# A change to a kernel

A Trainium2 kernel in Tile. Each change is traced through the code before it is run; then its result is given, and at the end why.

## The inputs

From the reference program:

~~~python
D_MODEL = 1024
BATCH = 1
SEQ = 256
DEPTH = 2
D_MIX = D_MODEL
HEAD_DIM = 64
N_FOX_HEADS = 4
N_GMLP_GROUPS = 4
N_NSA_HEADS = 4
N_NSA_KV = 1
N_POOL_GROUPS = 4
W_FOX = N_FOX_HEADS * HEAD_DIM
W_GMLP = N_GMLP_GROUPS * HEAD_DIM
W_NSA = N_NSA_HEADS * HEAD_DIM
W_POOL = N_POOL_GROUPS * HEAD_DIM
W_NSA_KV = N_NSA_KV * HEAD_DIM
IN_SPLITS = (W_FOX, W_FOX, W_FOX, N_FOX_HEADS, W_GMLP, W_GMLP, W_NSA, W_NSA_KV, W_NSA_KV, W_NSA_KV, W_NSA_KV, W_NSA_KV, W_NSA_KV, 3 * N_NSA_HEADS, W_POOL)
N_IN = 3 * W_FOX + N_FOX_HEADS + 2 * W_GMLP + W_NSA + 6 * W_NSA_KV + 3 * N_NSA_HEADS + W_POOL
D_FF = 2816
ROPE_THETA = 500000.0
ROPE_DIM = HEAD_DIM // 4
Q_BLOCK = 128
NSA_Q_BLOCK = 64
GMLP_CHUNK = 128
CMP_LEN = 32
CMP_STRIDE = 16
CMP_HIDDEN = 256
SEL_LEN = 64
SEL_TOP = 16
WINDOW = 512
POOL_SIZES = (2, 4, 8, 16)
FFN_RES_WEIGHT = 0.5
EPS = 1e-6
NEG_INF = -1e30
SEL_FORCE = 1e3
kernel_name = 'hybrid_fox_gmlp_nsa_pool_macaron'
F32 = jnp.float32
~~~

The reference program's inputs, by name, type and shape:

~~~text
x: float32 [1, 256, 1024]
ffn1_norm: float32 [2, 1024]
ffn1_w1: float32 [2, 1024, 2816]
ffn1_w3: float32 [2, 1024, 2816]
ffn1_w2: float32 [2, 2816, 1024]
mix_norm: float32 [2, 1024]
w_in: float32 [2, 1024, 2192]
w_out: float32 [2, 1024, 1024]
fox_f_bias: float32 [2, 4]
fox_q_norm: float32 [2, 64]
fox_k_norm: float32 [2, 64]
gmlp_v_norm: float32 [2, 256]
gmlp_w_s: float32 [2, 4, 128, 128]
gmlp_b_s: float32 [2, 4, 128]
nsa_q_norm: float32 [2, 64]
nsa_kc_norm: float32 [2, 64]
nsa_ks_norm: float32 [2, 64]
nsa_kw_norm: float32 [2, 64]
nsa_cmp_pos_k: float32 [2, 32, 64]
nsa_cmp_k_w1: float32 [2, 2048, 256]
nsa_cmp_k_w2: float32 [2, 256, 64]
nsa_cmp_pos_v: float32 [2, 32, 64]
nsa_cmp_v_w1: float32 [2, 2048, 256]
nsa_cmp_v_w2: float32 [2, 256, 64]
nsa_gate_bias: float32 [2, 12]
pool_w: float32 [2, 4, 64, 64]
pool_scale: float32 [2, 256]
ffn2_norm: float32 [2, 1024]
ffn2_w1: float32 [2, 1024, 2816]
ffn2_w3: float32 [2, 1024, 2816]
ffn2_w2: float32 [2, 2816, 1024]
~~~

## The kernel

This version passes the check below.

~~~python
from types import SimpleNamespace
import numpy as np
import concourse.bass as bass
import concourse.tile as tile
from concourse import mybir
from concourse._compat import with_exitstack
F32 = mybir.dt.float32
F32R = mybir.dt.float32r
AF = mybir.ActivationFunctionType
ALU = mybir.AluOpType
AX = mybir.AxisListType
PSUM = bass.MemoryType.PSUM
L = 2
T = 256
D = 1024
DFF = 2816
NM = DFF // 128
EPS = 1e-6
NEG = -1e30
NC = 15
_COLS = {}
_o = 0
for _n, _w in (("fq", 256), ("fk", 256), ("fv", 256), ("ff", 4), ("gu", 256), ("gv", 256), ("nq", 256),
               ("kc", 64), ("vc", 64), ("ks", 64), ("vs", 64), ("kw", 64), ("vw", 64), ("ng", 12), ("pz", 256)):
    _COLS[_n] = (_o, _w)
    _o += _w
NIN = _o
_GROUPS = {"A": ("kc", "vc", "gv"), "B": ("nq", "ks", "kw"), "D": ("fv", "vs", "vw", "ff", "ng"), "C": ("fq", "fk")}
_GW = {g: sum(_COLS[n][1] for n in ns) for g, ns in _GROUPS.items()}
_KORD = (2, 3, 6, 7, 4, 5, 0, 1)
def _offsets(items):
    at, o = {}, 0
    for n, w in items:
        at[n] = (o, w)
        o += w
    return at, o
_PAR, _NPAR = _offsets((("mix_g", 8), ("ffn2_g", 8), ("fgq", 1), ("fgk", 1), ("ngain", 384),
                        ("gvn", 256), ("bs", 256), ("bias16", 16), ("pos", 32), ("pscale", 2), ("kcn", 64),
                        ("cw2", 256), ("wsT", 512), ("pw", 256)))
_CON, _NCON = _offsets((("mask", 256),
                        ("rope", 64), ("crope", 32), ("cmask", 32), ("crow", 2), ("eighth", 14),
                        ("band", 1088), ("stack", 16)))
@with_exitstack
def tile_macaron(ctx, tc, xT, g0, const0, consts, params, w13, w2, wA, wB, wD, wC, wE, wcmp, wo, out):
    nc = tc.nc
    def pool(name, bufs, **kw):
        return ctx.enter_context(tc.tile_pool(name=name, bufs=bufs, **kw))
    const = pool("const", 1)
    raws = pool("raw", 3)
    spl = pool("spl", 4)
    tp = pool("tp", 15)
    wk = pool("wk", 2)
    at = pool("at", 6)
    w1p = pool("w1p", 1)
    s2p = pool("s2p", 15)
    pa = pool("pa", 4, space=PSUM)
    ph = pool("ph", 4, space=PSUM)
    def bank_a():
        a = pa.tile([128, 512], F32)
        return a
    def bank_h():
        h = ph.tile([128, 512], F32)
        return h
    def s2():
        s = s2p.tile([128, 512], F32)
        return s
    def halves(s):
        return s.rearrange("p (a n) -> p a n", a=2)
    def split(src, n, pieces=1, between=None, cuts=4):
        h = spl.tile([128, 2048], F32R)
        lo = spl.tile([128, 2048], F32R)
        r = raws.tile([128, 2048], F32)
        for q in range(pieces):
            if between is not None:
                between(q)
            c = slice(n * q // pieces, n * (q + 1) // pieces)
            nc.sync.dma_start(r[:, c], src[:, c])
            for i in range(q * cuts // pieces, (q + 1) * cuts // pieces):
                c = slice(n * i // cuts, n * (i + 1) // cuts)
                nc.scalar.activation(h[:, c], r[:, c], AF.Copy)
                nc.vector.tensor_tensor(lo[:, c], r[:, c], h[:, c].bitcast(F32), op=ALU.subtract)
        return h[:, :n], lo[:, :n]
    def split_scaled(src, scale, n=T):
        th = tp.tile([128, n], F32R)
        tl = tp.tile([128, n], F32R)
        if scale is None:
            nc.scalar.activation(th, src, AF.Copy)
            nc.vector.tensor_tensor(tl, src, th.bitcast(F32), op=ALU.subtract)
        else:
            nc.scalar.activation(th, src, AF.Copy, scale=scale)
            nc.vector.scalar_tensor_tensor(tl, src, scale, th.bitcast(F32), op0=ALU.mult, op1=ALU.subtract)
        return th, tl
    def mm3(o, wgt, mov, start, stop):
        nc.tensor.matmul(o, wgt[0], mov[0], start=start, stop=False)
        nc.tensor.matmul(o, wgt[0], mov[1], start=False, stop=False)
        nc.tensor.matmul(o, wgt[1], mov[0], start=False, stop=stop)
    nc.scalar.preload_act_table_set("silu_and_others")
    g0t = const.tile([128, 8 * L], F32)
    nc.sync.dma_start(g0t, g0)
    x = const.tile([128, 8, T], F32)
    c0t = const.tile([128, 384], F32)
    cst = const.tile([128, _NCON], F32)
    ident, tri1 = c0t[:, 0:128], c0t[:, 128:384]
    tri, ones = tri1[:, 0:128], tri1[:, 128:256]
    def C(name, p=128):
        o, w = _CON[name]
        return cst[0:p, o:o + w]
    mhalf = const.tile([128, 16], F32)
    nc.vector.memset(mhalf, -0.5)
    mask = C("mask")
    nkz = const.tile([128, 2, 2, 256], F32)
    fkz = const.tile([128, 2, 2, 256], F32)
    kcz = const.tile([128, 2, 16], F32)
    vbd = const.tile([128, 2, 128], F32)
    pcm = const.tile([128, 8, 32], F32)
    for tl0 in (nkz, fkz, kcz, vbd, pcm):
        nc.gpsimd.memset(tl0, 0.0)
    rope = C("rope").rearrange("p (a t c) -> p a t c", a=2, t=2)
    def inv_rms(ss, n, width, p=128):
        ms = wk.tile([128, 16], F32)
        nc.gpsimd.tensor_scalar(ms[:p, :width], ss, 1.0 / n, EPS, op0=ALU.mult, op1=ALU.add)
        iv = wk.tile([128, 16], F32)
        nc.gpsimd.tensor_tensor(iv[:p, :width], ms[:p, :width], mhalf[:p, :width], op=ALU.pow)
        return iv[:p, :width]
    class Norm:
        def __init__(self, gain, on_pool=False):
            self.gain, self.xs, self.sq, self.on_pool = gain, [], [], on_pool
        def chunk(self, k):
            self.xs.append(split_scaled(x[:, k, :], self.gain[:, k:k + 1]))
            if k % 2:
                j = s2()
                xk = x[:, k - 1:k + 1, :].rearrange("p a n -> p (a n)")
                if self.on_pool:
                    nc.gpsimd.tensor_tensor(j, xk, xk, op=ALU.mult)
                else:
                    nc.scalar.activation(j, xk, AF.Square)
                self.sq.append(j)
            if k % 4 == 3:
                b, a = self.sq.pop(), self.sq.pop()
                nc.gpsimd.tensor_tensor(a, a, b, op=ALU.add)
                self.sq.append(a)
        def rstd(self):
            a, b = self.sq
            nc.gpsimd.tensor_tensor(a, a, b, op=ALU.add)
            nc.gpsimd.tensor_tensor(a[:, 0:T], a[:, 0:T], a[:, T:2 * T], op=ALU.add)
            p = bank_h()
            for t in range(2):
                nc.tensor.matmul(p[:, t:t + 1], a[:, 128 * t:128 * t + 128], ones[:, 0:1], start=True, stop=True)
            ms = wk.tile([128, 2], F32)
            nc.vector.tensor_scalar(ms, p[:, 0:2], 1.0 / D, EPS, op0=ALU.mult, op1=ALU.add)
            rs = wk.tile([128, 2], F32)
            nc.gpsimd.tensor_tensor(rs, ms, mhalf[:, 0:2], op=ALU.pow)
            return rs
    def finish(k, acc, factor, norm):
        nc.vector.scalar_tensor_tensor(x[:, k, :], acc, factor, x[:, k, :], op0=ALU.mult, op1=ALU.add)
        if norm is not None:
            norm.chunk(k)
        else:
            nc.sync.dma_start(out[:, k, :], x[:, k, :])
    def bcast_rows(rstd):
        p = bank_h()
        for t in range(2):
            nc.tensor.transpose(p[:, 128 * t:128 * t + 128], rstd[:, t:t + 1].to_broadcast([128, 128]), ident)
        rb = wk.tile([128, T], F32)
        nc.vector.tensor_copy(rb, p[:, :T])
        return rb
    def ffn(l, f, norm, gain, at_step):
        accs = [halves(bank_a()) for _ in range(4)]
        hid, w2s = {}, {}
        st = {}
        def up(m, mid=None):
            if norm is None and m == 0:
                st["norm"] = Norm(g0t, True)
                def between(q):
                    nc.sync.dma_start(x[:, 2 * q:2 * q + 2, :], xT[:, 2 * q:2 * q + 2, :])
                    for k in (2 * q, 2 * q + 1):
                        st["norm"].chunk(k)
                h, lo = split(w13[l, f, m], 2048, 4, between)
            else:
                st.setdefault("norm", norm)
                h, lo = split(w13[l, f, m], 2048, 2 if m == 1 and norm is None else 1, cuts=4 if m < 3 else 2)
            if m % 2:
                w2s[m // 2] = split(w2[l, f, m // 2], 2048, cuts=4 if m < 3 else 2)
            for fn in at_step.get(m, ()):
                fn()
            hv = h.rearrange("p (k j f) -> p k j f", k=8, j=2)
            lv = lo.rearrange("p (k j f) -> p k j f", k=8, j=2)
            p = halves(bank_h())
            st[m] = p
            for k in range(8):
                if k == 4 and mid is not None:
                    mid()
                for j in range(2):
                    mm3(p[:, j, :], (hv[:, k, j, :], lv[:, k, j, :]), st["norm"].xs[k],
                        k == 0 and j == 0, k == 7 and j == 1)
        def act(m):
            hr = halves(s2())
            nc.vector.tensor_tensor(hr, st[m], st["rb"].unsqueeze(1).to_broadcast([128, 2, T]), op=ALU.mult)
            gt = hr[:, 0, :]
            nc.scalar.activation(gt, gt, AF.Silu)
            nc.vector.tensor_tensor(gt, gt, hr[:, 1, :], op=ALU.mult)
            hid[m] = split_scaled(gt, None)
        def down(m, half):
            h, lo = w2s[m // 2]
            for c in range(4 * half, 4 * half + 4):
                s = slice(D * (m % 2) + 128 * c, D * (m % 2) + 128 * c + 128)
                mm3(accs[c // 2][:, c % 2, :], (h[:, s], lo[:, s]), hid[m],
                    m == 0 and c % 2 == 0, m == NM - 1 and c % 2 == 1)
        late = [(m, 1) for m in range(NM - 4, NM)]
        def rows():
            st["rb"] = bcast_rows(st["rstd"])
            act(0)
            act(1)
        for m in range(NM):
            up(m, rows if m == 2 else None)
            if m == 1:
                st["rstd"] = st["norm"].rstd()
            if m == 2:
                down(0, 0)
                down(0, 1)
            if m > 1:
                act(m)
                down(m - 1, 0)
                if (m - 1, 1) not in late:
                    down(m - 1, 1)
        down(*late[0])
        down(*late[1])
        down(NM - 1, 0)
        nxt = None if gain is None else Norm(gain)
        for k in range(4):
            finish(k, accs[k // 2][:, k % 2, :], 0.5, nxt)
        down(*late[2])
        down(*late[3])
        for k in range(4, 8):
            finish(k, accs[k // 2][:, k % 2, :], 0.5, nxt)
        return nxt
    def mixer(l, norm, par):
        def Pm(name, p=128):
            o, w = _PAR[name]
            return par[0:p, o:o + w]
        xs = norm.xs
        oT = {}
        e = SimpleNamespace()
        def scales():
            e.rstd = norm.rstd()
            rs8 = wk.tile([128, 2, 14], F32)
            for t in range(2):
                nc.gpsimd.tensor_scalar(rs8[:, t, :], C("eighth"), e.rstd[:, t:t + 1], None, op0=ALU.mult)
            e.rs8 = rs8
        def project(wg, n):
            ps = [bank_a(), bank_a()]
            for q in range(2):
                h, lo = split(wg[q], 4 * n)
                for kk in range(4):
                    k = 4 * q + kk
                    s = slice(n * kk, n * kk + n)
                    for t in range(2):
                        tok = slice(128 * t, 128 * t + 128)
                        mm3(ps[t][:, :n], (xs[k][0][:, tok], xs[k][1][:, tok]), (h[:, s], lo[:, s]), k == 0, k == 7)
            return ps
        def head_scales(ps, nh, width, col):
            hs = wk.tile([128, 2, 8], F32)
            for t in range(2):
                sq = s2()
                nc.scalar.activation(sq[:, :width], ps[t][:, :width], AF.Square, scale=e.rstd[:, t:t + 1])
                nc.vector.tensor_reduce(hs[:, t, :nh], sq[:, :width].rearrange("p (h d) -> p h d", d=64),
                                        op=ALU.add, axis=AX.X)
            hi = wk.tile([128, 2, 8], F32)
            nc.gpsimd.tensor_scalar(hi[:, :, :nh], hs[:, :, :nh], 1.0 / 64, EPS, op0=ALU.mult, op1=ALU.add)
            hr = wk.tile([128, 2, 8], F32, name="hrt")
            nc.gpsimd.tensor_tensor(hr[:, :, :nh], hi[:, :, :nh],
                                    mhalf.rearrange("p (a b) -> p a b", a=2)[:, :, :nh], op=ALU.pow)
            ht = wk.tile([128, 2, 8], F32)
            nc.gpsimd.tensor_tensor(ht[:, :, :nh], hr[:, :, :nh], e.rs8[:, :, col:col + nh], op=ALU.mult)
            return ht
        def head_norm(ps, ht, nh, width):
            nt = [s2(), s2()]
            for t in range(2):
                nc.vector.tensor_tensor(nt[t][:, :width].rearrange("p (h d) -> p h d", d=64),
                                        ps[t][:, :width].rearrange("p (h d) -> p h d", d=64),
                                        ht[:, t, :nh].unsqueeze(2).to_broadcast([128, nh, 64]), op=ALU.mult)
            return nt
        def transposed(blocks):
            p = bank_h()
            for i, b in enumerate(blocks):
                nc.tensor.transpose(p[:, 128 * i:128 * i + 128], b, ident)
            return halves(p)
        def a_proj():
            e.pA = project(wA[l], 384)
        def a_evac():
            kcv = w1p.tile([128, 2, 192], F32)
            gv = halves(s2())
            for t in range(2):
                nc.scalar.activation(kcv[:, t, 0:128], e.pA[t][:, 0:128], AF.Copy, scale=e.rstd[:, t:t + 1])
                nc.vector.tensor_scalar(kcv[:, t, 128:192], e.pA[t][:, 0:64], e.rstd[:, t:t + 1], None, op0=ALU.mult)
                nc.scalar.activation(gv[:, t, :], e.pA[t][:, 128:384], AF.Gelu_apprx_tanh, scale=e.rstd[:, t:t + 1])
            e.kcv, e.gv = kcv, gv
        def cmp_windows():
            pk = transposed([e.kcv[:, t, 64 * a:64 * a + 128] for a in range(2) for t in range(2)])
            blk = halves(s2())[:, :, 0:16 * NC].rearrange("p a (s n) -> p a s n", n=NC)
            pos = Pm("pos").rearrange("p (a s) -> p a s", a=2)
            bhl = w1p.tile([128, 2, 16, 2 * NC], F32R)
            for a in range(2):
                for par2 in range(2):
                    rows = slice(64 * par2, 64 * par2 + 64)
                    src = pk[rows, a ^ par2, :].rearrange("p (n l) -> p l n", l=16)[:, par2::2, :]
                    for half in range(2):
                        pp = slice(8 * half, 8 * half + 8)
                        nc.vector.tensor_tensor(blk[rows, a, pp, :], src[:, :, half:half + NC],
                                                pos[rows, a, pp].unsqueeze(2).to_broadcast([64, 8, NC]), op=ALU.add)
                nc.scalar.activation(bhl[:, a, :, 0:NC], blk[:, a], AF.Copy)
                nc.vector.tensor_tensor(bhl[:, a, :, NC:2 * NC], blk[:, a], bhl[:, a, :, 0:NC].bitcast(F32),
                                        op=ALU.subtract)
            e.bhl = bhl
        def cmp_hidden(a):
            p = bank_h()
            for q in range(2):
                h, lo = split(wcmp[l, a, q], 2048)
                for s in range(8):
                    cs = slice(256 * s, 256 * s + 256)
                    nc.tensor.matmul(p[0:2 * NC, 0:256], e.bhl[:, a, 8 * q + s, :], h[:, cs],
                                     start=q == 0 and s == 0, stop=False)
                    nc.tensor.matmul(p[0:NC, 0:256], e.bhl[:, a, 8 * q + s, 0:NC], lo[:, cs],
                                     start=False, stop=q == 1 and s == 7)
            hid = wk.tile([32, 256], F32)
            nc.vector.tensor_copy(hid[0:2 * NC, :], p[0:2 * NC, 0:256])
            return hid
        def cmp_gelu(a, hid):
            p = bank_h().rearrange("p (h n) -> p h n", h=2)
            for hb in range(2):
                nc.tensor.matmul(p[:, hb, 0:NC], hid[0:2 * NC, 128 * hb:128 * hb + 128], C("stack", 2 * NC)[:, 0:NC],
                                 start=True, stop=True)
            if a == 0:
                ch = w1p.tile([128, 2, 16], F32)
                nc.scalar.activation(ch[:, :, 0:NC], p[:, :, 0:NC], AF.Gelu_apprx_tanh)
                e.ch = ch
            else:
                chv = w1p.tile([128, 2, 4, 32], F32)
                nc.gpsimd.memset(chv, 0.0)
                for hb in range(2):
                    e.gelu = nc.scalar.activation(chv[:, hb, :, 0:NC], p[:, hb, 0:NC].unsqueeze(1).to_broadcast([128, 4, NC]),
                                         AF.Gelu_apprx_tanh)
                e.chv = chv
        def cmp_out():
            cw2 = Pm("cw2").rearrange("p (a h d) -> p a h d", a=2, h=2)
            pv = bank_h()
            for hb in range(2):
                nc.tensor.matmul(pv[:, 0:64], e.chv[:, hb].rearrange("p g n -> p (g n)"), cw2[:, 1, hb, :],
                                 start=hb == 0, stop=hb == 1)
            for g in range(4):
                rows = slice(32 * g, 32 * g + 32)
                nc.vector.tensor_copy(vbd[rows, g // 2, 64 * (g % 2):64 * (g % 2) + 64], pv[rows, 0:64])
            pkc = bank_h()
            for hb in range(2):
                nc.tensor.matmul(pkc[0:NC, 0:64], e.ch[:, hb, 0:NC], cw2[:, 0, hb, :], start=hb == 0, stop=hb == 1)
            kss = wk.tile([128, 1], F32)
            kcn = w1p.tile([16, 128], F32)
            nc.scalar.activation(kcn[0:NC, 64:128], pkc[0:NC, 0:64], AF.Square, accum_out=kss[0:NC, :])
            kiv = inv_rms(kss[0:NC, :], 64, 1, NC)
            nc.vector.scalar_tensor_tensor(kcn[0:NC, 0:64], pkc[0:NC, 0:64], kiv, Pm("kcn", NC), op0=ALU.mult,
                                           op1=ALU.mult)
            cr = C("crope", NC).rearrange("p (a c) -> p a c", a=2)
            ct = w1p.tile([16, 32], F32)
            nc.vector.tensor_tensor(ct[0:NC, 0:16], kcn[0:NC, 0:16], cr[:, 0, :], op=ALU.mult)
            nc.vector.tensor_tensor(ct[0:NC, 16:24], kcn[0:NC, 8:16], cr[:, 1, 0:8], op=ALU.mult)
            nc.vector.tensor_tensor(ct[0:NC, 24:32], kcn[0:NC, 0:8], cr[:, 1, 8:16], op=ALU.mult)
            nc.vector.tensor_tensor(kcn[0:NC, 0:16], ct[0:NC, 0:16], ct[0:NC, 16:32], op=ALU.add)
            nc.vector.tensor_copy(kcn[0:NC, 64:128], kcn[0:NC, 0:64])
            e.kcn = kcn
        def cmp_keys():
            p = bank_h()
            nc.tensor.transpose(p[:, 0:NC], e.kcn[0:NC, :], ident[0:NC, 0:NC])
            for par2 in range(2):
                rows = slice(64 * par2, 64 * par2 + 64)
                nc.vector.tensor_copy(kcz[rows, par2, 0:NC], p[rows, 0:NC])
        def u_proj():
            h, lo = split(wE[l, 0], 2048)
            pu = halves(bank_h())
            for c in range(2):
                for k in range(8):
                    s = slice(256 * k + 128 * c, 256 * k + 128 * c + 128)
                    mm3(pu[:, c, :], (h[:, s], lo[:, s]), xs[k], k == 0, k == 7)
            e.pu = pu
        def u_evac():
            rb = bcast_rows(e.rstd)
            uT = halves(s2())
            nc.vector.tensor_tensor(uT, e.pu, rb.unsqueeze(1).to_broadcast([128, 2, 256]), op=ALU.mult)
            nc.scalar.activation(uT, uT, AF.Gelu_apprx_tanh)
            e.uT = uT
        def gate_norm():
            gsq = halves(s2())
            nc.scalar.activation(gsq, e.gv, AF.Square)
            gss = wk.tile([128, 8], F32)
            nc.vector.tensor_reduce(gss, gsq.rearrange("p t (g d) -> p (t g) d", d=64), op=ALU.add, axis=AX.X)
            giv = inv_rms(gss, 64, 8)
            gvn = halves(s2())
            nc.vector.tensor_tensor(gvn.rearrange("p t (g d) -> p (t g) d", d=64),
                                    e.gv.rearrange("p t (g d) -> p (t g) d", d=64),
                                    giv.unsqueeze(2).to_broadcast([128, 8, 64]), op=ALU.mult)
            nc.vector.tensor_tensor(gvn, gvn, Pm("gvn").unsqueeze(1).to_broadcast([128, 2, 256]), op=ALU.mult)
            wsT = s2().rearrange("p (g t) -> p g t", g=4)
            nc.vector.tensor_tensor(wsT, Pm("wsT").rearrange("p (g t) -> p g t", g=4),
                                    tri.unsqueeze(1).to_broadcast([128, 4, 128]), op=ALU.mult)
            e.gvn, e.wsT = gvn, wsT
        def gate_mix():
            pg = halves(bank_h())
            for g in range(4):
                rows = slice(64 * (g % 2), 64 * (g % 2) + 64)
                for t in range(2):
                    nc.tensor.matmul(pg[rows, g // 2, 128 * t:128 * t + 128], e.gvn[:, t, 64 * g:64 * g + 64],
                                     e.wsT[:, g, :], start=True, stop=True)
            go = halves(s2())
            bs = Pm("bs").rearrange("p (c n) -> p c n", c=2)
            for c in range(2):
                nc.vector.tensor_tensor(go[:, c, :].rearrange("p (t n) -> p t n", t=2),
                                        pg[:, c, :].rearrange("p (t n) -> p t n", t=2),
                                        bs[:, c, :].unsqueeze(1).to_broadcast([128, 2, 128]), op=ALU.add)
            nc.vector.tensor_tensor(go, go, e.uT, op=ALU.mult)
            for c in range(2):
                oT[2 + c] = split_scaled(go[:, c, :], None)
        def z_proj():
            h, lo = split(wE[l, 1], 2048)
            pz = halves(bank_h())
            for t in range(2):
                tok = slice(128 * t, 128 * t + 128)
                for k in range(8):
                    s = slice(256 * k, 256 * k + 256)
                    mm3(pz[:, t, :], (xs[k][0][:, tok], xs[k][1][:, tok]), (h[:, s], lo[:, s]), k == 0, k == 7)
            z = halves(s2())
            for t in range(2):
                nc.scalar.activation(z[:, t, :], pz[:, t, :], AF.Copy, scale=e.rstd[:, t:t + 1])
            e.z = z
        def pool_mix():
            band = C("band").rearrange("p (g n) -> p g n", g=4)
            pp = halves(bank_h())
            for g in range(4):
                o = pp[64 * (g % 2):64 * (g % 2) + 64, g // 2, :]
                zg = slice(64 * g, 64 * g + 64)
                nc.tensor.matmul(o[:, 0:128], e.z[:, 0, zg], band[:, g, 0:128], start=True, stop=False)
                nc.tensor.matmul(o[:, 128:256], e.z[:, 1, zg], band[:, g, 128:256], start=False, stop=False)
                nc.tensor.matmul(o[:, 128:144], e.z[:, 0, zg], band[:, g, 256:272], start=False, stop=True)
            po = halves(s2())
            nc.scalar.activation(po, pp, AF.Copy)
            e.po = po
        def pool_out():
            pw = Pm("pw").rearrange("p (c e) -> p c e", c=2)
            py = halves(bank_h())
            for c in range(2):
                nc.tensor.matmul(py[:, c, :], pw[:, c, :], e.po[:, c, :], start=True, stop=True)
            for c in range(2):
                oT[6 + c] = split_scaled(py[:, c, :], Pm("pscale")[:, c:c + 1])
        def b_proj():
            e.pB = project(wB[l], 384)
        def b_stats():
            e.hB = head_scales(e.pB, 6, 384, 8)
        def b_post():
            nt = head_norm(e.pB, e.hB, 6, 384)
            nqk = w1p.tile([128, 2, 448], F32)
            nq = nqk[:, :, 0:384].rearrange("p t (h d) -> p t h d", d=64)
            for t in range(2):
                nc.vector.tensor_tensor(nqk[:, t, 0:384], nt[t][:, 0:384], Pm("ngain"), op=ALU.mult)
            ra = w1p.tile([128, 2, 6, 16], F32)
            rc = w1p.tile([128, 2, 6, 16], F32)
            def tab(i, c0, c1):
                return rope[:, i, :, c0:c1].unsqueeze(2).to_broadcast([128, 2, 6, c1 - c0])
            nc.vector.tensor_tensor(ra, nq[:, :, :, 0:16], tab(0, 0, 16), op=ALU.mult)
            nc.vector.tensor_tensor(rc[:, :, :, 0:8], nq[:, :, :, 8:16], tab(1, 0, 8), op=ALU.mult)
            nc.vector.tensor_tensor(rc[:, :, :, 8:16], nq[:, :, :, 0:8], tab(1, 8, 16), op=ALU.mult)
            nc.vector.tensor_tensor(nq[:, :, :, 0:16], ra, rc, op=ALU.add)
            nc.vector.tensor_copy(nqk[:, :, 384:448], nqk[:, :, 256:320])
            e.nqk = nqk
        def keys(dst, p, scale):
            for par2 in range(2):
                rows = slice(64 * par2, 64 * par2 + 64)
                nc.scalar.activation(dst[rows, :, par2, :], p[rows], AF.Copy,
                                     scale=1.0 if scale is None else scale[rows])
        def b_heads():
            nqT = halves(s2())
            p = transposed([e.nqk[:, t, 128 * i:128 * i + 128] for i in range(2) for t in range(2)])
            nc.scalar.activation(nqT, p, AF.Copy)
            p = transposed([e.nqk[:, t, 256 + 64 * i:384 + 64 * i] for i in range(2) for t in range(2)])
            keys(nkz, p, None)
            e.nqT = nqT
        def d_proj():
            e.pD = project(wD[l], 400)
        def d_post():
            v = w1p.tile([128, 2, 384], F32)
            gl = w1p.tile([128, 2, 16], F32)
            for t in range(2):
                nc.vector.scalar_tensor_tensor(gl[:, t, :], e.pD[t][:, 384:400], e.rstd[:, t:t + 1], Pm("bias16"),
                                               op0=ALU.mult, op1=ALU.add)
                nc.scalar.activation(v[:, t, :], e.pD[t][:, 0:384], AF.Copy, scale=e.rstd[:, t:t + 1])
            e.v, e.gl = v, gl
        def gates():
            gate = w1p.tile([128, 2, 12], F32)
            with tc.issue_after(e.gelu.ins):
                tables = nc.scalar.preload_act_table_set("natural_log_exp_and_others")
            with tc.issue_after(tables.ins):
                nc.scalar.activation(gate, e.gl[:, :, 4:16], AF.Exp, scale=-1.0)
            nc.vector.tensor_scalar(gate, gate, 1.0, None, op0=ALU.add)
            nc.vector.reciprocal(gate, gate)
            zf = e.gl[:, :, 0:4]
            lf = w1p.tile([128, 2, 4], F32)
            nc.vector.scalar_tensor_tensor(lf, zf, -1.0, zf, op0=ALU.mult, op1=ALU.min)
            nc.scalar.activation(lf, lf, AF.Exp)
            nc.scalar.activation(lf, lf, AF.Ln, bias=1.0)
            nc.vector.scalar_tensor_tensor(lf, zf, 0.0, lf, op0=ALU.min, op1=ALU.subtract)
            e.lf, e.g4 = lf, gate.rearrange("p t (h b) -> p t h b", b=3)
        def forget_sums():
            pc = bank_h()
            nc.tensor.matmul(pc[:, 0:4], tri, e.lf[:, 0, :], start=True, stop=True)
            nc.tensor.matmul(pc[:, 4:8], ones, e.lf[:, 0, :], start=True, stop=False)
            nc.tensor.matmul(pc[:, 4:8], tri, e.lf[:, 1, :], start=False, stop=True)
            cc = wk.tile([128, 2, 4], F32)
            nc.vector.tensor_copy(cc.rearrange("p t h -> p (t h)"), pc[:, 0:8])
            ncc = wk.tile([128, 2, 4], F32)
            nc.vector.tensor_scalar(ncc.rearrange("p t h -> p (t h)"), pc[:, 0:8], -1.0, None, op0=ALU.mult)
            e.cc, e.ncc = cc, ncc
        def fox_bias(hh):
            b = s2()
            p = bank_h()
            for t in range(2):
                nc.tensor.transpose(p[:, 128 * t:128 * t + 128], e.ncc[:, t, hh:hh + 1].to_broadcast([128, 128]), ident)
            nc.vector.scalar_tensor_tensor(b[:, 0:128], p[:, 0:128], e.cc[:, 0, hh:hh + 1], mask[:, 128:256],
                                           op0=ALU.add, op1=ALU.add)
            nc.vector.scalar_tensor_tensor(b[:, 128:384], p[:, 0:256], e.cc[:, 1, hh:hh + 1], mask,
                                           op0=ALU.add, op1=ALU.add)
            return b[:, 0:128], b[:, 128:384]
        def c_proj():
            e.pC = project(wC[l], 512)
        def c_stats():
            e.hC = head_scales(e.pC, 8, 512, 0)
        def c_post():
            e.fqk = head_norm(e.pC, e.hC, 8, 512)
        def c_heads():
            fqT = halves(s2())
            p = transposed([e.fqk[t][:, 128 * i:128 * i + 128] for i in range(2) for t in range(2)])
            nc.scalar.activation(fqT, p, AF.Copy, scale=Pm("fgq"))
            p = transposed([e.fqk[t][:, 256 + 128 * i:384 + 128 * i] for i in range(2) for t in range(2)])
            keys(fkz, p, Pm("fgk"))
            e.fqT = fqT
        def cmp_scores():
            p = bank_h()
            for t in range(2):
                for pair in range(2):
                    o = 32 * (2 * t + pair)
                    nc.tensor.matmul(p[:, o:o + 32].rearrange("p (a n) -> p a n", a=2)[:, :, 0:NC],
                                     e.nqT[:, pair, 128 * t:128 * t + 128], kcz[:, :, 0:NC], start=True, stop=True)
            sc = w1p.tile([128, 2, 4, 16], F32)
            nc.vector.tensor_tensor(sc[:, :, :, 0:NC],
                                    p[:, 0:128].rearrange("p (t h n) -> p t h n", t=2, h=4)[:, :, :, 0:NC],
                                    C("cmask").rearrange("p (t n) -> p t n", t=2)[:, :, 0:NC].unsqueeze(2)
                                    .to_broadcast([128, 2, 4, NC]), op=ALU.add)
            sc8 = sc.rearrange("p t h n -> p (t h) n")[:, :, 0:NC]
            cmx = wk.tile([128, 8], F32)
            nc.vector.tensor_reduce(cmx, sc8, op=ALU.max, axis=AX.X)
            nc.vector.tensor_tensor(sc8, sc8, cmx.unsqueeze(2).to_broadcast([128, 8, NC]), op=ALU.subtract)
            nc.scalar.activation(sc8, sc8, AF.Exp)
            csm = wk.tile([128, 8], F32)
            nc.vector.tensor_reduce(csm, sc8, op=ALU.add, axis=AX.X)
            crv = wk.tile([128, 2, 4], F32)
            nc.vector.reciprocal(crv.rearrange("p t h -> p (t h)"), csm)
            nc.vector.tensor_tensor(crv, crv, e.g4[:, :, :, 0], op=ALU.mult)
            nc.vector.tensor_tensor(crv, crv, C("crow").unsqueeze(2).to_broadcast([128, 2, 4]), op=ALU.mult)
            nc.vector.tensor_tensor(pcm[:, :, 0:NC], sc8,
                                    crv.rearrange("p t h -> p (t h)").unsqueeze(2).to_broadcast([128, 8, NC]),
                                    op=ALU.mult)
        def cmp_weights():
            p = bank_h()
            for t in range(2):
                nc.tensor.transpose(p[:, 128 * t:128 * t + 128],
                                    pcm[:, 4 * t:4 * t + 4, :].rearrange("p h n -> p (h n)"), ident)
            pcT = w1p.tile([128, 256], F32)
            nc.scalar.activation(pcT, p[:, 0:256], AF.Copy)
            e.pcT = pcT
        def scores(jb):
            s = bank_h()
            nc.tensor.matmul(s[:, 0:128], jb.q()[:, 0:128], jb.k[:, 0:128], start=True, stop=True)
            nc.tensor.matmul(s[:, 128:384], jb.q()[:, 128:256], jb.k[:, 0:256], start=True, stop=True)
            bias = jb.bias()
            sn = s2()
            nm = at.tile([128, 2], F32)
            sm = at.tile([128, 2], F32)
            for t, c in enumerate((slice(0, 128), slice(128, 384))):
                nc.vector.tensor_tensor_reduce(out=sn[:, c], in0=s[:, c], in1=bias[t], op0=ALU.add, op1=ALU.min,
                                               scale=-1.0, scalar=3e38, accum_out=nm[:, t:t + 1])
                nc.scalar.activation(sn[:, c], sn[:, c], AF.Exp, scale=-1.0, bias=nm[:, t:t + 1],
                                     accum_out=sm[:, t:t + 1])
            jb.s, jb.sm = sn, sm
        def weights(jb):
            rv = at.tile([128, 2], F32)
            nc.vector.reciprocal(rv, jb.sm)
            if jb.branch is not None:
                nc.vector.tensor_tensor(rv, rv, e.g4[:, :, jb.hh, jb.branch], op=ALU.mult)
            for t, c in enumerate((slice(0, 128), slice(128, 384))):
                nc.vector.tensor_scalar(jb.s[:, c], jb.s[:, c], rv[:, t:t + 1], None, op0=ALU.mult)
            p = bank_h()
            for i in range(3):
                nc.tensor.transpose(p[:, 128 * i:128 * i + 128], jb.s[:, 128 * i:128 * i + 128], ident)
            pT = s2()
            nc.scalar.activation(pT[:, 0:384], p[:, 0:384], AF.Copy)
            jb.pT = pT
        def values(jb):
            if jb.first:
                e.acc = bank_a()
            rows = slice(64 * (jb.hh % 2), 64 * (jb.hh % 2) + 64)
            nc.tensor.matmul(e.acc[rows, 0:256], e.v[:, 0, jb.v:jb.v + 64], jb.pT[:, 0:256], start=jb.branch != 2,
                             stop=False)
            nc.tensor.matmul(e.acc[rows, 128:256], e.v[:, 1, jb.v:jb.v + 64], jb.pT[:, 256:384], start=False,
                             stop=jb.branch is None)
            if jb.done is not None and jb.branch is not None:
                nc.tensor.matmul(e.acc[:, 0:256], vbd[:, jb.hh // 2, :], e.pcT, start=False, stop=True)
            if jb.done is not None:
                oT[jb.done] = split_scaled(e.acc[:, 0:256], None)
        jobs = []
        for hh in range(4):
            for br in (1, 2):
                jobs.append(SimpleNamespace(
                    hh=hh, branch=br, q=lambda hh=hh: e.nqT[:, hh // 2, :], k=nkz[:, (br - 1) ^ (hh % 2), hh % 2, :],
                    bias=lambda: (mask[:, 128:256], mask), v=192 + 64 * br, first=hh % 2 == 0 and br == 1,
                    done=4 + hh // 2 if hh % 2 and br == 2 else None))
        for hh in range(4):
            jobs.append(SimpleNamespace(
                hh=hh, branch=None, q=lambda hh=hh: e.fqT[:, hh // 2, :], k=fkz[:, hh // 2, hh % 2, :],
                bias=lambda hh=hh: fox_bias(hh), v=64 * hh, first=hh % 2 == 0, done=hh // 2 if hh % 2 else None))
        def attention(i):
            if i < len(jobs):
                scores(jobs[i])
            if 0 <= i - 2 < len(jobs):
                weights(jobs[i - 2])
            if 0 <= i - 4 < len(jobs):
                values(jobs[i - 4])
        a_proj()
        u_proj()
        scales()
        a_evac()
        z_proj()
        cmp_windows()
        u_evac()
        gate_norm()
        b_proj()
        hk = cmp_hidden(0)
        b_stats()
        gate_mix()
        hv = cmp_hidden(1)
        cmp_gelu(0, hk)
        b_post()
        pool_mix()
        cmp_gelu(1, hv)
        d_proj()
        pool_out()
        cmp_out()
        d_post()
        b_heads()
        gates()
        for i in range(2):
            attention(i)
        c_proj()
        cmp_keys()
        forget_sums()
        c_stats()
        for i in range(2, 4):
            attention(i)
        cmp_scores()
        for i in range(4, 5):
            attention(i)
        c_post()
        cmp_weights()
        for i in range(5, 7):
            attention(i)
        c_heads()
        for i in range(7, len(jobs) + 4):
            attention(i)
        nxt = Norm(Pm("ffn2_g"))
        for d in range(2):
            accs = [halves(bank_a()), halves(bank_a())]
            for q in range(2):
                h, lo = split(wo[l, d, q], 2048)
                for c in range(4):
                    for kk in range(4):
                        s = slice(512 * kk + 128 * c, 512 * kk + 128 * c + 128)
                        mm3(accs[c // 2][:, c % 2, :], (h[:, s], lo[:, s]), oT[_KORD[4 * q + kk]],
                            q == 0 and kk == 0 and c % 2 == 0, q == 1 and kk == 3 and c % 2 == 1)
            for c in range(4):
                finish(4 * d + c, accs[c // 2][:, c % 2, :], 1.0, nxt)
        return nxt
    norm = None
    for l in range(L):
        par = const.tile([128, _NPAR], F32, name="par")
        steps = {2: [lambda: nc.sync.dma_start(par, params[l])]}
        if l == 0:
            steps[1] = [lambda: nc.sync.dma_start(c0t, const0)]
            steps[3] = [lambda: nc.sync.dma_start(cst, consts)]
        o, w = _PAR["mix_g"]
        norm = ffn(l, 0, norm, par[:, o:o + w], steps)
        norm = mixer(l, norm, par)
        norm = ffn(l, 1, norm, None if l == L - 1 else g0t[:, 8 * l + 8:8 * l + 16], {})
def _constants():
    f = np.float32
    s, t = np.arange(128)[:, None], np.arange(128)[None, :]
    c = {}
    c["mask"] = np.concatenate([np.zeros((128, 128)), np.where(t <= s, 0.0, NEG)], 1)
    first = np.concatenate([np.eye(128), s <= t, np.ones((128, 128))], 1).astype(f)
    inv = f(500000.0) ** (-np.arange(8, dtype=f) * f(2.0) / f(16))
    def tables(pos):
        ang = (pos.astype(f)[:, None] * inv[None, :]).astype(np.float64)
        return np.concatenate([np.cos(ang)] * 2, 1), np.concatenate([-np.sin(ang), np.sin(ang)], 1)
    co, si = tables(np.arange(T))
    c["rope"] = np.stack([co.reshape(2, 128, 16), si.reshape(2, 128, 16)]).transpose(2, 0, 1, 3).reshape(128, 64)
    end = np.arange(NC) * 16 + 31
    co, si = tables(end)
    c["crope"] = np.zeros((128, 32))
    c["crope"][:NC] = np.concatenate([co, si], 1)
    tok = (np.arange(2)[None, :] * 128 + np.arange(128)[:, None])
    cm = np.where(end[None, None, :] <= tok[:, :, None], 0.0, NEG)
    c["cmask"] = np.concatenate([cm, np.zeros((128, 2, 1))], 2).reshape(128, 32)
    c["crow"] = (tok >= 31).astype(f)
    c["eighth"] = np.tile(np.array([0.125] * 4 + [1.0] * 4 + [0.125] * 4 + [1.0] * 2), (128, 1))
    band = np.zeros((128, 4, 272))
    for g, win in enumerate((2, 4, 8, 16)):
        ss, tt = np.arange(T)[:, None], np.arange(T)[None, :]
        m = ((ss <= tt) & (ss > tt - win)) / np.minimum(tt + 1, win) - (ss == tt)
        band[:, g, 0:128] = m[0:128, 0:128]
        band[:, g, 128:256] = m[128:256, 128:256]
        band[:, g, 256:272] = m[0:128, 128:144]
    c["band"] = band.reshape(128, 1088)
    c["stack"] = np.zeros((128, 16))
    c["stack"][0:NC, 0:NC] = c["stack"][NC:2 * NC, 0:NC] = np.eye(NC)
    return first, np.concatenate([np.asarray(c[n], dtype=f).reshape(128, w) for n, (_, w) in _CON.items()], 1)
def _pack(a):
    f = np.float32
    a = {k: np.asarray(v) for k, v in a.items()}
    col = lambda g: g.reshape(L, -1, 128).transpose(0, 2, 1)
    rep = lambda g: np.broadcast_to(g[:, None, :], (L, 128, g.shape[-1]))
    p = {}
    p["mix_g"], p["ffn2_g"] = col(a["mix_norm"]), col(a["ffn2_norm"])
    p["fgq"] = np.tile(a["fox_q_norm"], (1, 2))[:, :, None]
    p["fgk"] = np.tile(a["fox_k_norm"], (1, 2))[:, :, None]
    p["ngain"] = rep(np.concatenate([np.tile(a["nsa_q_norm"], (1, 4)), a["nsa_ks_norm"], a["nsa_kw_norm"]], 1))
    p["gvn"] = rep(a["gmlp_v_norm"])
    p["bs"] = np.repeat(a["gmlp_b_s"].reshape(L, 2, 2, 128), 64, axis=2).transpose(0, 2, 1, 3)
    p["bias16"] = rep(np.concatenate([a["fox_f_bias"], a["nsa_gate_bias"]], 1))
    pos = np.stack([a["nsa_cmp_pos_k"], a["nsa_cmp_pos_v"]], 1)
    p["pos"] = pos.reshape(L, 2, 16, 2, 64).transpose(0, 3, 4, 1, 2)
    p["pscale"] = col(a["pool_scale"])
    p["kcn"] = rep(a["nsa_kc_norm"])
    cw2 = np.stack([a["nsa_cmp_k_w2"], a["nsa_cmp_v_w2"]], 1)
    p["cw2"] = cw2.reshape(L, 2, 2, 128, 64).transpose(0, 3, 1, 2, 4)
    p["wsT"] = a["gmlp_w_s"].transpose(0, 3, 1, 2)
    pw = np.zeros((L, 2, 64, 2, 2, 64), f)
    for e in range(2):
        pw[:, e, :, :, e, :] = a["pool_w"][:, e::2].transpose(0, 2, 1, 3)
    p["pw"] = pw
    params = np.concatenate([np.asarray(p[n], dtype=f).reshape(L, 128, w) for n, (_, w) in _PAR.items()], 2)
    rows = lambda w: w.reshape(L, 8, 128, -1).transpose(0, 2, 1, 3)
    w13, w2 = [], []
    for i in (1, 2):
        up = np.stack([a[f"ffn{i}_w1"], a[f"ffn{i}_w3"]], 1).reshape(L, 2, 8, 128, NM, 128)
        w13.append(up.transpose(0, 4, 3, 2, 1, 5).reshape(L, NM, 128, 2048))
        w2.append(a[f"ffn{i}_w2"].reshape(L, NM // 2, 2, 128, D).transpose(0, 1, 3, 2, 4).reshape(L, NM // 2, 128, 2048))
    win = {n: a["w_in"][:, :, o:o + w] for n, (o, w) in _COLS.items()}
    def group(names):
        w = rows(np.concatenate([win[n] for n in names], 2))
        return w.reshape(L, 128, 2, -1).transpose(0, 2, 1, 3)
    cw1 = np.stack([a["nsa_cmp_k_w1"], a["nsa_cmp_v_w1"]], 1).reshape(L, 2, 2, 8, 128, 256)
    wo = a["w_out"].reshape(L, 8, 128, 2, 512)[:, list(_KORD)].reshape(L, 2, 4, 128, 2, 512)
    x = a["x"][0]
    const0, consts = _constants()
    return {
        "xT": x.T.reshape(8, 128, T).transpose(1, 0, 2),
        "g0": a["ffn1_norm"].reshape(L, 8, 128).transpose(2, 0, 1).reshape(128, 16),
        "const0": const0,
        "consts": consts,
        "params": params,
        "w13": np.stack(w13, 1), "w2": np.stack(w2, 1),
        "wA": group(_GROUPS["A"]), "wB": group(_GROUPS["B"]), "wD": group(_GROUPS["D"]), "wC": group(_GROUPS["C"]),
        "wE": np.stack([rows(win["gu"]).reshape(L, 128, 2048), rows(win["pz"]).reshape(L, 128, 2048)], 1),
        "wcmp": cw1.transpose(0, 1, 2, 4, 3, 5).reshape(L, 2, 2, 128, 2048),
        "wo": wo.transpose(0, 4, 1, 3, 2, 5).reshape(L, 2, 2, 128, 2048),
    }
def kernel(**inputs):
    import concourse.bacc as bacc
    from concourse.bass_utils import run_bass_kernel_spmd
    nc = bacc.Bacc("TRN2", target_bir_lowering=False, num_devices=1)
    arrays, args = {}, []
    for name, a in _pack(inputs).items():
        a = np.ascontiguousarray(a)
        arrays[f"in_{name}_dram"] = a
        args.append(nc.dram_tensor(f"in_{name}_dram", a.shape, mybir.dt.from_np(a.dtype), kind="ExternalInput").ap())
    args.append(nc.dram_tensor("out_0_dram", (128, 8, T), F32, kind="ExternalOutput").ap())
    with tile.TileContext(nc) as tc:
        tile_macaron(tc, *args)
    r = run_bass_kernel_spmd(nc, [arrays], core_ids=[0])
    return np.ascontiguousarray(r.results[0]["out_0_dram"].transpose(2, 1, 0).reshape(1, T, D))
~~~

## The check

Each version is built for the chip and then run in the instruction-level simulator with its race detector on. The run must end, and the outputs must be finite and agree with the reference within bounds. A version can fail by a data race, a semaphore race, a deadlock, NaN or inf, wrong values, a read of memory that it has not written, or a refusal by the build. The simulator fills memory that was never written with NaN and refuses most reads of bytes that still belong to an earlier tile. Tile gives a tile its slot at its first write; tiles of one tag take their slots in the order in which the code first writes them, while other ready work may be reordered; a deadlock over slots is found when the kernel is built. The race detector takes semaphore waits and drains, with what follows from them, as order. Queue order serves between TensorE's matmuls and transposes, except in the row-tile case below; on another engine it does not order a compute instruction's write after an earlier compute instruction's read, whatever the distance. It also counts as data races, when nothing orders them, two engines on one PSUM bank and 32-partition quadrant, reads included; two matmuls from different row tiles of one tiling mode into one bank and quadrant; and two Pool instructions in which different Q7 cores both read or both write the same 16 partitions, the cores being counted from each operand's start partition. A wait on an engine's compute instruction covers its earlier compute instructions. Most reads of SBUF or PSUM bytes last written under another tensor's name are refused, padding included.

## Change 1, to the kernel above

~~~diff
--- before.py
+++ after.py
@@ -66,20 +66,20 @@
         return s
     def halves(s):
         return s.rearrange("p (a n) -> p a n", a=2)
-    def split(src, n, pieces=1, between=None, cuts=4):
+    def split(src, n, cuts=4, load=True):
         h = spl.tile([128, 2048], F32R)
         lo = spl.tile([128, 2048], F32R)
         r = raws.tile([128, 2048], F32)
-        for q in range(pieces):
-            if between is not None:
-                between(q)
-            c = slice(n * q // pieces, n * (q + 1) // pieces)
-            nc.sync.dma_start(r[:, c], src[:, c])
-            for i in range(q * cuts // pieces, (q + 1) * cuts // pieces):
-                c = slice(n * i // cuts, n * (i + 1) // cuts)
+        def part(a, b):
+            nc.sync.dma_start(r[:, a:b], src[:, a:b])
+            for i in range(a, b, n // cuts):
+                c = slice(i, min(i + n // cuts, b))
                 nc.scalar.activation(h[:, c], r[:, c], AF.Copy)
                 nc.vector.tensor_tensor(lo[:, c], r[:, c], h[:, c].bitcast(F32), op=ALU.subtract)
-        return h[:, :n], lo[:, :n]
+        if load:
+            part(0, n)
+            return h[:, :n], lo[:, :n]
+        return h[:, :n], lo[:, :n], part
     def split_scaled(src, scale, n=T):
         th = tp.tile([128, n], F32R)
         tl = tp.tile([128, n], F32R)
@@ -95,8 +95,12 @@
         nc.tensor.matmul(o, wgt[0], mov[1], start=False, stop=False)
         nc.tensor.matmul(o, wgt[1], mov[0], start=False, stop=stop)
     nc.scalar.preload_act_table_set("silu_and_others")
+    idle = const.tile([128, 256], F32)
+    nc.vector.memset(idle, 0.0)
+    hot = bank_h()
+    for _ in range(5):
+        nc.tensor.matmul(hot[:, :256], idle[:, :128], idle, start=True, stop=True)
     g0t = const.tile([128, 8 * L], F32)
-    nc.sync.dma_start(g0t, g0)
     x = const.tile([128, 8, T], F32)
     c0t = const.tile([128, 384], F32)
     cst = const.tile([128, _NCON], F32)
@@ -166,33 +170,47 @@
         return rb
     def ffn(l, f, norm, gain, at_step):
         accs = [halves(bank_a()) for _ in range(4)]
-        hid, w2s = {}, {}
+        first = norm is None
+        if first:
+            norm = Norm(g0t, True)
+        w13s, hid, w2s = {}, {}, {}
         st = {}
+        def w2_slot(i):
+            w2s[i] = split(w2[l, f, i], 2048, cuts=4 if i < 1 else 2)
+        def up_products(m, k):
+            h, lo = w13s[m]
+            for j in range(2):
+                c = slice(256 * k + 128 * j, 256 * k + 128 * j + 128)
+                mm3(st[m][:, j, :], (h[:, c], lo[:, c]), norm.xs[k], k == 0 and j == 0, k == 7 and j == 1)
+        def up_first():
+            parts = []
+            for m in range(2):
+                st[m] = halves(bank_h())
+                h, lo, part = split(w13[l, f, m], 2048, load=False)
+                w13s[m] = h, lo
+                parts.append(part)
+            for a, b in ((0, 1), (1, 2), (2, 4), (4, 6), (6, 8)):
+                nc.sync.dma_start(x[:, a:b, :], xT[:, a:b, :])
+                if a == 0:
+                    nc.sync.dma_start(g0t, g0)
+                for k in range(a, b):
+                    norm.chunk(k)
+                for part in parts:
+                    part(256 * a, 256 * b)
+                for k in range(a, b):
+                    for m in range(2):
+                        up_products(m, k)
         def up(m, mid=None):
-            if norm is None and m == 0:
-                st["norm"] = Norm(g0t, True)
-                def between(q):
-                    nc.sync.dma_start(x[:, 2 * q:2 * q + 2, :], xT[:, 2 * q:2 * q + 2, :])
-                    for k in (2 * q, 2 * q + 1):
-                        st["norm"].chunk(k)
-                h, lo = split(w13[l, f, m], 2048, 4, between)
-            else:
-                st.setdefault("norm", norm)
-                h, lo = split(w13[l, f, m], 2048, 2 if m == 1 and norm is None else 1, cuts=4 if m < 3 else 2)
+            w13s[m] = split(w13[l, f, m], 2048, cuts=4 if m < 3 else 2)
             if m % 2:
-                w2s[m // 2] = split(w2[l, f, m // 2], 2048, cuts=4 if m < 3 else 2)
+                w2_slot(m // 2)
             for fn in at_step.get(m, ()):
                 fn()
-            hv = h.rearrange("p (k j f) -> p k j f", k=8, j=2)
-            lv = lo.rearrange("p (k j f) -> p k j f", k=8, j=2)
-            p = halves(bank_h())
-            st[m] = p
+            st[m] = halves(bank_h())
             for k in range(8):
-                if k == 4 and mid is not None:
+                if k == (3 if first else 4) and mid is not None:
                     mid()
-                for j in range(2):
-                    mm3(p[:, j, :], (hv[:, k, j, :], lv[:, k, j, :]), st["norm"].xs[k],
-                        k == 0 and j == 0, k == 7 and j == 1)
+                up_products(m, k)
         def act(m):
             hr = halves(s2())
             nc.vector.tensor_tensor(hr, st[m], st["rb"].unsqueeze(1).to_broadcast([128, 2, T]), op=ALU.mult)
@@ -211,10 +229,15 @@
             st["rb"] = bcast_rows(st["rstd"])
             act(0)
             act(1)
+            if first:
+                w2_slot(0)
         for m in range(NM):
-            up(m, rows if m == 2 else None)
+            if not (first and m < 2):
+                up(m, rows if m == 2 else None)
+            elif m == 0:
+                up_first()
             if m == 1:
-                st["rstd"] = st["norm"].rstd()
+                st["rstd"] = norm.rstd()
             if m == 2:
                 down(0, 0)
                 down(0, 1)
@@ -689,7 +712,7 @@
         par = const.tile([128, _NPAR], F32, name="par")
         steps = {2: [lambda: nc.sync.dma_start(par, params[l])]}
         if l == 0:
-            steps[1] = [lambda: nc.sync.dma_start(c0t, const0)]
+            steps[2].insert(0, lambda: nc.sync.dma_start(c0t, const0))
             steps[3] = [lambda: nc.sync.dma_start(cst, consts)]
         o, w = _PAR["mix_g"]
         norm = ffn(l, 0, norm, par[:, o:o + w], steps)
~~~

### Trace

**Step 1. Hunks in order.**
- `split` loses `pieces`/`between`. It gains `load`, an inner `part(a, b)` and, with `load=False`, a third return value. Tags `h`, `lo` (pool `spl`, 4 each) and `r` (`raw`, 3).
- New `idle` [128, 256] in `const`, a memset, a PSUM tile `hot` from `bank_h` (pool `ph`, 4), and five matmuls. The `g0t` load leaves this place.
- `ffn`: `first`, `w13s`, `w2_slot`, `up_products`, `up_first`; `up` is shortened and `mid` runs at k = 3 when first.
- `rows` gains `w2_slot(0)` when first.
- The `m` loop skips `up` for m < 2 when first, and calls `up_first()` at m = 0. `rstd` now comes from `norm`.
- `steps`: the `c0t` load moves from `steps[1]` to the front of `steps[2]`.

**Step 2. `split` and `part`.** With `load=True`, `part(0, 2048)` and cuts = 4 step by 512: (0,512) to (1536,2048). For `project`, n = 4·384 = 1536 steps by 384, and n = 1600 steps by 400; both divide evenly. With `load=False`, the calls are `part(0,256)`, `part(256,512)`, `part(512,1024)`, `part(1024,1536)` and `part(1536,2048)`. The first two are clipped by `min(i + 512, b)` to 256 columns. Together they cover all 2048 columns, each once. Each slice of `h` and `lo` is written before `up_products(m, k)` reads columns 256k to 256k+255 for k in [a, b). Column use agrees with the old view "(k j f)", where offset is 256k + 128j + f. This closes.

**Step 3. Warm-up matmuls.** `nc.vector.memset(idle, 0.0)` writes all 256 columns before the reads. Each matmul has a stationary of 128 columns and a moving operand of 256, and writes 1 KiB per partition of one bank with start=True. That is legal: SBUF inputs, PSUM output, at most 512 fp32. The five writes are all on TensorE, one row tile, so queue order serves. Nothing reads `hot`, so it can be released after the fifth. `idle` adds 1 KiB per partition; small growth.

**Step 4. `g0t` load.** Is `g0t` read before its load? In `up_first` the pass a = 0 runs `nc.sync.dma_start(x[:, 0:1, :], ...)`, then `nc.sync.dma_start(g0t, g0)`, then `norm.chunk(0)`, which reads `self.gain[:, 0:1]`. The write comes first in code, so the dependence is recorded. `Norm(g0t, True)` only stores the handle. Later, `g0t[:, 8*l+8:...]` is used for layer 1, long afterwards. Closed by the load at `if a == 0`.

**Step 5. `x` and chunks.** Pairs: (0,1), (1,2), then (2,4), (4,6), (6,8). `chunk(1)` squares `x[:, 0:2]`, both loaded by then; `chunk(3)` squares 2:4, and so on. The `sq` list after chunk 7 holds two tiles, as `a, b = self.sq` needs. `th`/`tl`: 8 of 15 slots.

**Step 6. Slots.** `ph` in order: `hot`, `st[0]`, `st[1]`, the `rstd` bank, `st[2]`, the `bcast_rows` bank. The fifth needs `hot` back, which depends only on its matmuls. The sixth needs the `rstd` bank back, freed by the `tensor_scalar` into `ms`. No cycle. `spl`: w13[0], w13[1], w13[2], w2[0] fill four. w13[3] takes the slot of w13[0], whose readers ended in `up_first`. w2[1] takes that of w13[1]. `down(0, ·)` and `down(1, ·)` read `w2s[0]`, set in `rows` at m = 2, before `down(0, 0)`. No cycle here either.

**Step 7. The moved `c0t` load.** The tile is split by `ident, tri1 = c0t[:, 0:128], c0t[:, 128:384]` and `tri, ones = tri1[:, 0:128], tri1[:, 128:256]`, so `ones` is columns 256 to 383 of `c0t`. The only writer of `c0t` is `nc.sync.dma_start(c0t, const0)`. Who reads `ones` first, and when?

In `rstd`: `nc.tensor.matmul(p[:, t:t + 1], a[...], ones[:, 0:1], start=True, stop=True)`. The loop for l = 0, f = 0:
- m = 0: `not (first and m < 2)` is False; `up_first()` runs. It contains no `at_step` call.
- m = 1: the condition is False again, and m is not 0, so no `up`. Then `if m == 1: st["rstd"] = norm.rstd()` runs, and traces two matmuls with `ones[:, 0:1]` as moving operand.
- m = 2: `up(2, rows)` runs `for fn in at_step.get(m, ())`, whose first entry is now the `c0t` load.

So the read of column 256 of `c0t` is written in the code before the sole write. Before the change, `steps[1]` ran inside `up(1)`, ahead of `rstd` at m = 1.

**Step 8. Could the order be mended by scheduling?** Tile derives RAW, WAR and WAW from access history in code order. A read that is traced first has no earlier writer to depend on; the later DMA becomes a write after that read and would be made to wait for it. Reordering cannot put the load ahead. A tile's slot comes with its first write as well, so at the matmul `c0t` has none. Could another line write `c0t` earlier? The memsets cover `mhalf`, `nkz`, `fkz`, `kcz`, `vbd`, `pcm` and `idle`; not `c0t`. The read therefore meets bytes never written: either refused as such at the access, or NaN taken into the sums.

**Step 9. Remaining places.** `ident` in `bcast_rows` is read in `rows` at k = 3 of `up(2)`, after the `at_step` loop of m = 2, so that one is ordered. `cst` at step 3 and `par` at step 2 keep their places; `par` is read in the `finish` calls at the end. For later `ffn` calls `first` is False, `up(0)` and `up(1)` run, and `w2_slot(0)` comes from `up(1)`.

**Step 10. Weighing.** One fault stands, certain on every schedule: `rstd` at m = 1 reads `ones` before `c0t` is loaded at m = 2. The NaN that would follow in `rs` and all tokens is a consequence of the unwritten read, and a slot deadlock is a less likely face of the same line. Forecast: the check should stop on a read of memory never written.

Verdict before the run: it reads memory that it has not written, or goes out of bounds (chance of passing: 3 in 100).

### Result

The version read memory that it had not written, or went out of bounds.

~~~text
RuntimeError: Attempt to read data for sbuf tensor c0t_96 (id: 9) accessed memory that's uninitialized
~~~

## Trying a fix

Step 7 already found this fault: the uninitialized tensor `c0t_96` (id 9) is `c0t`, whose column 256, `ones[:, 0:1]`, is read by `rstd` at m = 1 before the load in `steps[2]`. The repair loads it once, at the end of `up_first`, ahead of `rstd`.

~~~diff
--- before.py
+++ after.py
@@ -201,4 +201,5 @@
                     for m in range(2):
                         up_products(m, k)
+            nc.sync.dma_start(c0t, const0)
         def up(m, mid=None):
             w13s[m] = split(w13[l, f, m], 2048, cuts=4 if m < 3 else 2)
@@ -713,5 +714,4 @@
         steps = {2: [lambda: nc.sync.dma_start(par, params[l])]}
         if l == 0:
-            steps[2].insert(0, lambda: nc.sync.dma_start(c0t, const0))
             steps[3] = [lambda: nc.sync.dma_start(cst, consts)]
         o, w = _PAR["mix_g"]
~~~

`up_first` runs only for the first `ffn` call, at m = 0, so the load now precedes every read of `ones`, `ident` and `tri`, and each read gets a dependence on it. No tile or byte is added. The `ph` order with `hot` and the `spl` order with `w2s[0]` in fourth place close on recount. What remains is a later fault hidden behind the early stop, in the interleaved start or in `rows` at k = 3; none is seen. Chance of passing: 91 in 100.

The patched version passed the check.

The run confirms that one load at the end of `up_first` lets `rstd` read `ones`; the patched version was not run on a chip. The fault is cured with no more order than needed. Only the placing of the `c0t` load at m = 2 is given up. Neither hunk was tested alone. `steps[1]` would still be skipped in the first `ffn`, should a later change put work there.

## Why change 1 failed

The deciding rule is that a read traced before its tile's only write gets no dependence on that write; the later load can only be ordered after the read. It follows from Tile's tracking in code order.

Before the change, `up(1)` ran `steps[1]`, holding the load, ahead of `rstd` at m = 1. On a chip the result would be wrong too (not run): whatever bytes lay there would serve as ones in the sum of squares, spoiling the row scales.

The trace in hindsight. Step 7 decided it, by walking m = 0, 1 and 2. Step 8 ruled out another writer and any rescue by reordering.

The first result settles the doubt left in step 8, "either refused as such at the access, or NaN taken into the sums": the read was refused as uninitialized. It also settles step 10's "a slot deadlock is a less likely face": the program was built and run up to the read.

Recounted, and in keeping with the pass of the patched version: the five parts covering 2048 columns, `idle` at 1 KiB per partition, the `ph` and `spl` orders, and `sq` ending with two tiles. None of these rested on left-out lines.

To carry over. When a change skips loop trips that also ran hooked work such as `at_step` loads, or moves such a load to a later trip, list every reader of the loaded tile, slices under other names included, and check that the load is traced before the first one.
